# A change to a kernel

A Trainium2 kernel in raw Bass. Each change is traced through the code before it is run; then its result is given, and at the end why.

## The inputs

From the reference program:

~~~python
D_MODEL = 1024
BATCH = 1
SEQ = 256
DEPTH = 1
N_HEADS_ATTN = 8
HEAD_DIM = 64
ROPE_DIM = HEAD_DIM // 4
ROPE_THETA = 500000.0
N_HEADS_IDX = 8
IDX_DIM = 64
TOPK_MAX = 256
Q_BLOCK = 128
N_POOL_GROUPS = 4
POOL_GROUP_DIM = 64
POOL_WINDOWS = (2, 4, 8, 16)
N_MEM = 256
N_HEADS_MEM = 4
N_BRANCHES = 3
N_EXPERTS = 32
TOP_K = 4
D_EXPERT = D_MODEL
SWIGLU_ALPHA = 1.702
SWIGLU_LIMIT = 7.0
MOE_BLOCK = 128
EPS = 1e-6
ATTN_W = N_HEADS_ATTN * HEAD_DIM
POOL_W = N_POOL_GROUPS * POOL_GROUP_DIM
MEM_W = N_HEADS_MEM * HEAD_DIM
IDXQ_W = N_HEADS_IDX * IDX_DIM
IN_SPLITS = (ATTN_W, ATTN_W, ATTN_W, IDXQ_W, IDX_DIM, N_HEADS_IDX, POOL_W, MEM_W)
IN_W = sum(IN_SPLITS)
kernel_name = "hybrid_dsa_pool_memory_moe_block"
_drawn_inputs = setup_inputs
def setup_inputs(seed: int = 0) -> dict:
    key = jax.random.key(seed)
    ks = jax.random.split(key, 24)
    f32 = jnp.float32
    L = DEPTH
    def nrm(k, shape, fan_in):
        return jax.random.normal(k, shape, f32) * (fan_in ** -0.5)
    def gain(k, shape):
        return 1.0 + 0.05 * jax.random.normal(k, shape, f32)
    def bias(k, shape, s=0.02):
        return s * jax.random.normal(k, shape, f32)
    return {
        "x": jax.random.normal(ks[0], (BATCH, SEQ, D_MODEL), f32),
        "mem": jax.random.normal(ks[1], (BATCH, N_MEM, D_MODEL), f32),
        "norm_mix_g": gain(ks[2], (L, D_MODEL)),
        "w_in": nrm(ks[3], (L, D_MODEL, IN_W), D_MODEL),
        "w_gate": nrm(ks[4], (L, D_MODEL, N_BRANCHES * D_MODEL), D_MODEL),
        "b_gate": bias(ks[5], (L, N_BRANCHES * D_MODEL)),
        "w_proj_attn": nrm(ks[6], (L, ATTN_W, D_MODEL), ATTN_W),
        "w_proj_pool": nrm(ks[7], (L, POOL_W, D_MODEL), POOL_W),
        "w_proj_mem": nrm(ks[8], (L, MEM_W, D_MODEL), MEM_W),
        "pool_w_group": nrm(ks[9], (L, N_POOL_GROUPS, POOL_GROUP_DIM, POOL_GROUP_DIM), POOL_GROUP_DIM),
        "pool_scale": gain(ks[10], (L, POOL_W)),
        "mem_norm_g": gain(ks[11], (L, D_MODEL)),
        "w_mem_kv": nrm(ks[12], (L, D_MODEL, 2 * MEM_W), D_MODEL),
        "w_out": nrm(ks[13], (L, D_MODEL, D_MODEL), D_MODEL),
        "norm_ffn_g": gain(ks[14], (L, D_MODEL)),
        "w_router": nrm(ks[15], (L, D_MODEL, N_EXPERTS), D_MODEL),
        "b_router": bias(ks[16], (L, N_EXPERTS), 0.01),
        "w_up": nrm(ks[17], (L, N_EXPERTS, D_MODEL, 2 * D_EXPERT), D_MODEL),
        "b_up": bias(ks[18], (L, N_EXPERTS, 2 * D_EXPERT)),
        "w_down": nrm(ks[19], (L, N_EXPERTS, D_EXPERT, D_MODEL), D_EXPERT),
        "b_down": bias(ks[20], (L, N_EXPERTS, D_MODEL)),
        "norm_final_g": gain(ks[21], (D_MODEL,)),
    }
def setup_inputs(seed=0):
    import zlib
    import numpy as np
    out = dict(_drawn_inputs(seed))
    spreads = {}
    factors = {'b_gate': 3.714, 'mem_norm_g': 3.436, 'b_up': 5.587, 'b_down': 6.378}
    for name, (base, spread) in spreads.items():
        noise = np.random.default_rng([zlib.crc32(name.encode()), seed]).standard_normal(out[name].shape)
        drawn = base * np.exp(spread * noise) if base else spread * noise
        out[name] = __import__('jax').numpy.asarray(drawn.astype(out[name].dtype))
    for name, factor in factors.items():
        out[name] = (out[name] * factor).astype(out[name].dtype)
    return out
~~~

## The kernel

This version passes the check below. Parts that the changes do not touch are left out, as marked.

~~~python
from contextlib import ExitStack
import concourse.bass as bass
from concourse import mybir
F32 = mybir.dt.float32
BF16 = mybir.dt.bfloat16
F32R = mybir.dt.float32r
I32 = mybir.dt.int32
ALU = mybir.AluOpType
ACT = mybir.ActivationFunctionType
AX = mybir.AxisListType
P = 128
S = 256
B = S // P
D = 1024
KC = D // P
M = 256
HEADS = 8
IHEADS = 8
MHEADS = 4
MPAIRS = MHEADS // 2
PAIRS = (MHEADS + HEADS) // 2
HD = 64
# ... lines 23 to 26 left out
NE = 32
TOP = 4
FE = 1024
EPS = 1e-6
# ... lines 31 to 37 left out
C_Q, C_K, C_V, C_IQ, C_IK, C_IW, C_U, C_QM = 0, 512, 1024, 1536, 2048, 2112, 2120, 2376
IN_W = 2632
A_W = C_QM - C_IK
# ... lines 41 to 45 left out
FRONT = ["A", "IQ", "Q", "K", "V", "QM", "KV", "G0", "G1", "G2", "G3", "G4", "G5", "PA", "PPM", "O0", "O1"]
UP_W = 2 * FE
UP_CHUNKS = D // P
DOWN_W = 2 * D
DOWN_SLOTS = FE // P // 2
DOWN0 = UP_CHUNKS * UP_W
RING_W = DOWN0 + DOWN_SLOTS * DOWN_W
PIECE_W = 2 * UP_W
UP_PIECES = UP_CHUNKS // 2
# ... lines 55 to 60 stand in the diff
assert UP_W == DOWN_W and NE % GROUP == 0 and LOOP * PIECES == WSLOTS
UNITS = [(name, "rows", j) for name in ("A", "IQ", "Q", "K", "V") for j in range(KC // 2)]
UNITS += [("QM", "cols", c) for c in range(2)]
UNITS += [(f"G{g}", "cols", c) for g in range(6) for c in range(4)]
UNITS += [("P", "cols", f) for f in range(D // P)]
UNITS += [(f"O{hf}", "rows", j) for hf in range(2) for j in range(KC // 2)]
P_UNIT = UNITS.index(("P", "cols", 0))
O_UNIT = UNITS.index(("O0", "rows", 0))
assert FRONT.index("PPM") == FRONT.index("PA") + 1 and FRONT.index("PA") % RING_SLOTS < RING_SLOTS - 1
XE_BANK, PUT_BANK, ACT_BANK, DOWN_BANK, XET_BANK = 2, 5, 0, 5, 2
SUM_BANKS = (3, 4, 6, 7)
# ... lines 72 to 75 left out
def psum_jobs():
    jobs = [("gains", "dve")]
    jobs += [(("xT", j), "dve") for j in range(4)]
    jobs += [(("A", b), "dve") for b in range(B)]
    jobs += [(("IQ", b), "act") for b in range(B)]
    jobs += [(("memT", j), "dve") for j in range(4)]
# ... lines 82 to 120 left out
def unit_read(u):
    name, kind, j = UNITS[u]
    if name in ("O0", "O1"):
        hf = int(name[1])
# ... lines 125 to 136 left out
def hybrid_layer_kernel(nc, x, mem, w_in, w_gate, w_proj_attn, w_proj_pool, w_proj_mem, gains, pool_w_group,
# ... lines 138 to 140 left out
    with ctx:
        def sb(name, shape, dt=F32):
            return ctx.enter_context(nc.sbuf_tensor(name, shape, dt))
        def sem(name):
            return ctx.enter_context(nc.semaphore(name))
# ... lines 146 to 156 left out
        h_s = sb("h_s", [P, B, D])
        xn_at = nc.sbuf_base + (-nc.sbuf_base) % 32
        xn_area = sb("xn_area", [P, B, D])
        xn_parts = nc.alloc_sbuf_tensor_at("xn_parts", [P, 8, S], F32R, offset=xn_at)
        def at(name, shape, offset, dt=F32):
# ... lines 162 to 165 left out
        gate_area = at("gate_area", [P, 3 * KC, S], gm_at)
# ... lines 167 to 169 left out
        mem_s = at("mem_s", [P, B, D], mem_at)
# ... lines 171 to 181 left out
        memT = at("memT", [P, KC, M], memT_at)
# ... lines 183 to 205 left out
        before = sb("before", [P, P], BF16)
# ... lines 207 to 213 left out
        st = sb("st", [P, 32])
        eps_s = sb("eps_s", [P, 1])
# ... lines 216 to 225 left out
        def view(area, start, *dims):
            n = 1
            for d in dims:
                n *= d
            flat = area[:].rearrange("p a b -> p (a b)") if len(area.shape) == 3 else area[:]
            flat = flat[:, start:start + n]
            if len(dims) == 2:
                return flat.rearrange("p (a b) -> p a b", a=dims[0])
            if len(dims) == 3:
                return flat.rearrange("p (a b c) -> p a b c", a=dims[0], b=dims[1])
            return flat
# ... lines 237 to 253 left out
        bias = view(ib_area, P + 2 * S, P + S)
# ... lines 255 to 262 left out
        pooledT = view(pT_s, 0, G // 2, S)
        relu_s = lg_s
        mix_t = view(memT, 0, 2, S)
        x2T = view(xn_area, 0, KC, S)
        b_rows = view(mem_s, 0, 512 + 256)
        b_split = [view(mem_s, 768 + 384 * i, 384).bitcast(BF16) for i in range(3)]
        b_part = misc[:, :].bitcast(BF16)
        wr_s = rope_t[:, :, :, :].rearrange("p a h r -> p (a h r)").rearrange("p (k e) -> p k e", e=NE)
        parts_T = view(gate_area, 2048, B, P)
        glu = view(gate_area, 2048, FE // 2)
        lin = view(gate_area, 2560, FE // 2)
        act_s = lin
        xeT = view(gate_area, 3072, KC // 2, P)
        actT = view(gate_area, 3584, KC // 2, P)
        put = rope_t[:, :, :, :].rearrange("p a h r -> p (a h r)").rearrange("p (b c) -> p b c", b=B)
        wslot = [ring[:, n * PIECE_W:(n + 1) * PIECE_W] for n in range(PIECES)]
        wslot += [view(qe_area, 0, PIECE_W), view(gm_area, 4096, PIECE_W), view(xv_area, 0, PIECE_W),
                  view(my_area, 0, PIECE_W), view(pl_area, 2 * S, PIECE_W), late_slot[:, :]]
        y_s = view(pT_s, 0, D // 2)
        xe_s = view(pT_s, 0, D // 2)
# ... lines 283 to 292 stand in the diff
        got_late = sem("got_late")
        got_router = sem("got_router")
        got_bias = sem("got_bias")
        bias_split = sem("bias_split")
        got_block = [sem(f"got_block{i}") for i in range(RING_SLOTS)]
        got_piece = [sem(f"got_piece{i}") for i in range(WSLOTS)]
# ... lines 299 to 310 left out
        inverse = sem("inverse")
        lin_ready = sem("lin_ready")
        squares = sem("squares")
        scaled = sem("scaled")
# ... lines 315 to 325 left out
        route_max = sem("route_max")
        route_exp = sem("route_exp")
        selected = sem("selected")
# ... lines 329 to 334 stand in the diff
        slots_ready = sem("slots_ready")
        put_ready = sem("put_ready")
        gathered = sem("gathered")
# ... lines 338 to 341 left out
        putT_ready = sem("putT_ready")
        glu_done = sem("glu_done")
        up_done = sem("up_done")
# ... lines 345 to 350 stand in the diff
        actT_ready = sem("actT_ready")
        y_ready = sem("y_ready")
        put_done = sem("put_done")
        stored = sem("stored")
        block = ctx.enter_context(nc.Block())
        def ring_block(n, cols):
            s = (n % RING_SLOTS) * RS
            return ring[:, s:s + KC * cols].rearrange("p (k n) -> p k n", n=cols)
        def rows(w):
            return w.rearrange("(k p) n -> p k n", p=P)
        def unit_views(u):
            name, kind, j = UNITS[u]
            cols = {"A": A_W, "QM": 256, "P": D}.get(name, 512)
            w = ring_block(FRONT.index("PA" if name == "P" else name), cols)
            src = w[:, 2 * j:2 * j + 2, :] if kind == "rows" else w[:, :, j * P:(j + 1) * P]
            k, n = src.shape[1], src.shape[2]
            hi, lo = (buf[:, 0:k * n] for buf in unit_buf[unit_place(u)])
            return src, hi.rearrange("p (k n) -> p k n", n=n), lo.rearrange("p (k n) -> p k n", n=n)
        def block_arrived(eng, name):
            n = FRONT.index(name)
            eng.wait_ge(got_block[n % RING_SLOTS], 16 * (n // RING_SLOTS + 1))
            return n
# ... lines 373 to 381 left out
        def _(sp):
            for b in range(B):
                sp.dma_start(h_s[:, b, :], x[0, b * P:(b + 1) * P, :]).then_inc(got_x[b], 16)
            win = rows(w_in[0])
            wgt = rows(w_gate[0])
            src = {"A": [(win[:, :, C_IK:C_QM], 0)], "IQ": [(win[:, :, C_IQ:C_IK], 0)], "Q": [(win[:, :, C_Q:C_K], 0)],
# ... lines 388 to 391 left out
            for g in range(6):
                src[f"G{g}"] = [(wgt[:, :, 512 * g:512 * (g + 1)], 0)]
            def turn_bias():
                sp.wait_ge(bias_split, 1)
                for i in range(3):
                    for q in range(4):
                        rows_of, row = slice(NE * q, NE * (q + 1)), slice(NE * i, NE * (i + 1))
                        sp.dma_start(b_part[row, 512 * q:512 * q + 512], b_split[i][rows_of, 0:512])\
                          .then_inc(got_parts, 16)
                        sp.dma_start(b_part[row, UP_W + 256 * q:UP_W + 256 * q + 256], b_split[i][rows_of, 512:768])\
                          .then_inc(got_parts, 16)
            for n, name in enumerate(FRONT):
                if name == "PA":
                    turn_bias()
                if n >= RING_SLOTS:
                    before_it = FRONT[n - RING_SLOTS]
                    if before_it in LAST_SPLIT:
                        sp.wait_ge(lo_ready, LAST_SPLIT[before_it])
                    else:
                        sp.wait_ge(bank_filled, LAST_USE[before_it])
                for ap, at in src[name]:
# ... lines 413 to 418 stand in the diff
                if name == "IQ":
                    sp.dma_start(mem_s[:], mem.rearrange("a (b p) d -> p (a b) d", p=P)).then_inc(got_mem, 16)
                if name == "K":
                    consts = [(iota[:], iota_c), (before_f[:], before_c), (causal[:], causal_c), (fold[:], expert_c),
# ... lines 423 to 425 left out
                              (br_s[:, 0, :], b_router.to_broadcast([P, NE])), (br_s[:, 1, :], b_router.to_broadcast([P, NE]))]
                    for dst, s in consts:
                        sp.dma_start(dst, s).then_inc(got_const, 16)
            def load(e, n, slot):
                if n < UP_PIECES:
# ... lines 431 to 437 stand in the diff
                    if last[q] == name:
                        load(0, q, q)
            sp.wait_ge(bank_filled, FILLED["o", PAIRS - 1])
            load(1, 0, 6)
            sp.wait_ge(act_emptied, EMPTIED["gate", 3 * KC - 1])
            load(1, 2, 8)
            load(1, 4, 10)
            sp.wait_ge(lo_ready, LAST_SPLIT["P"])
            load_over("PA")
            load_over("PPM")
            sp.wait_ge(bank_filled, FILLED["br", KC - 1, 2])
            load(0, 4, 4)
            sp.wait_ge(got_parts, 24 * 16)
            sp.wait_ge(merged_lo_ready, KC)
            load(1, 1, 7)
            for name in ("O0", "O1"):
                sp.wait_ge(lo_ready, LAST_SPLIT[name])
                load_over(name)
            assert unit_place(O_UNIT + 5) == 4 and unit_read(O_UNIT + 5)[0] == "unit_used"
            sp.wait_ge(unit_used, unit_read(O_UNIT + 5)[1])
            load(1, 3, 9)
            sp.wait_ge(bank_filled, FILLED["out", B - 1, 1])
            load(0, 5, 5)
            sp.wait_ge(bank_filled, FILLED["part", B - 1])
            load(1, 5, 11)
            def load_loop(n, g):
                for m in range(WSLOTS):
                    sp.wait_ge(piece_used, n * WSLOTS + (m - WSLOTS + 1))
                    load(g * LOOP + m // PIECES, m % PIECES, m)
            with sp.Fori(1, LOOPS) as g:
                load_loop(g, g)
            sp.wait_ge(route_done, 1)
            rounds = rounds_of(sp)
            with sp.If(rounds > 1):
                with sp.Fori(1, rounds) as r:
                    with sp.Fori(0, LOOPS) as g:
# ... lines 474 to 482 stand in the diff
        def _(pool):
            nc.gpsimd.memset(ones, 1.0).then_inc(ones_set, 1)
            for u in range(len(UNITS)):
                src, hi, lo = unit_views(u)
                pool.wait_ge(hi_ready, u + 1)
                nc.gpsimd.tensor_tensor(lo, src, hi.bitcast(F32), ALU.subtract).then_inc(lo_ready, 1)
        @block.scalar
        def _(act):
            own = [0]
            def link(ins):
                own[0] += 1
                ins.then_inc(act_own, 1)
                act.wait_ge(act_own, own[0])
            act.dma_start(ident[:], ident_c).then_inc(got_ident, 16)
            act.dma_start(graw[0:gains.shape[0], :], gains).then_inc(got_gains, 16)
            def squares_of(src, at, b, unused=None):
                return nc.scalar.activation(view(gate_area, 2048 + 1024 * b, D) if unused is None else unused, src[:, b, :],
                                            ACT.Square, accum_out=st[:, at + b:at + b + 1])
            def root(at):
                nc.scalar.activation(st[:, at + 4:at + 6], st[:, at:at + 2], ACT.Sqrt, bias=eps_s[:, 0:1],
                                     scale=1.0 / D).then_inc(squares, 1)
            def split(u):
                if u == O_UNIT:
                    act.wait_ge(bank_filled, FILLED["gate", 3 * KC - 1])
# ... lines 507 to 513 stand in the diff
                        block_arrived(act, UNITS[u][0])
                src, hi, _ = unit_views(u)
# ... lines 516 to 526 stand in the diff
            split(0)
            act.wait_ge(dve_emptied, EMPTIED["gains"])
            for j in range(4):
                t = empty(("xT", j))
                for c in range(2):
                    k = 2 * j + c
                    ins = nc.scalar.activation(xT_hi[:, k, :], t[:, c * S:(c + 1) * S], ACT.Copy, scale=gT[:, k:k + 1])
                ins.then_inc(xT_hi_ready, 1)
# ... lines 535 to 546 stand in the diff
                src_ap = t if part is None else part(t)
                nc.scalar.activation(dst, src_ap, ACT.Copy).then_inc(act_emptied, 1)
            def pair(t):
                return t.rearrange("p (c s) -> p c s", c=2)
            for b in range(B):
                copy(("IQ", b), iq_s[:, b, :])
            for u in range(11, 15):
                split(u)
# ... lines 555 to 559 left out
            for u in range(15, 19):
                split(u)
# ... lines 562 to 571 left out
            act.wait_ge(bank_filled, FILLED["memT", 3])
# ... lines 573 to 600 left out
            def exps(n):
# ... lines 602 to 604 left out
                for b in range(B):
# ... lines 606 to 609 left out
                    ins = nc.scalar.activation(p_s[:, n % 2, b * S:b * S + w], src_ap, ACT.Exp,
                                               bias=sm[:, n % 2, b:b + 1], scale=HD ** -0.5,
                                               accum_out=sm[:, n % 2, 2 + b:3 + b])
# ... lines 613 to 618 left out
            def copy_pT(n):
# ... lines 620 to 622 left out
                if n < MHEADS:
                    nc.scalar.activation(pT_s[:, n % 2, :], t, ACT.Copy).then_inc(act_emptied, 1)
                else:
                    nc.scalar.activation(pT_s[:, n % 2, 0:S + P], t[:, 0:S + P], ACT.Copy).then_inc(act_emptied, 1)
# ... lines 627 to 650 left out
            def copy_x2T(b, hf):
                t = empty(("x2T", b, hf))
                nc.scalar.activation(x2T[:, 4 * hf:4 * hf + 4, b * P:(b + 1) * P],
                                     t.rearrange("p (k s) -> p k s", k=4), ACT.Copy).then_inc(act_emptied, 1)
            copy_x2T(0, 0)
            copy_x2T(1, 0)
            for b in range(B):
                act.wait_ge(dve_emptied, EMPTIED["out", b, 0])
                nc.scalar.activation(unused[:, 0:512], h_s[:, b, 0:512], ACT.Square,
                                     accum_out=st[:, 16 + b:17 + b]).then_inc(first_squares, 1)
# ... lines 661 to 664 left out
            for b in range(B):
                nc.scalar.activation(parts_T[:, b, :], empty(("part", b))[:, 0:P], ACT.Copy).then_inc(act_emptied, 1)
# ... lines 667 to 672 left out
            def copy_gathered(i):
                act.wait_ge(gathered, i + 1)
                nc.scalar.activation(xe_s, psum[:, XE_BANK, :], ACT.Copy).then_inc(xe_copied, 1)
# ... lines 676 to 678 left out
            with act.Fori(0, rounds) as r:
                with act.Fori(0, NE // GROUP) as g:
                    for u in range(GROUP):
                        e = g * GROUP + u
                        i = r * NE + e
                        copy_gathered(i + 1)
                        act.wait_ge(glu_ready, i + 1)
                        nc.scalar.activation(psum[:, ACT_BANK, :], glu, ACT.Sigmoid, scale=ALPHA).then_inc(sig_ready, 1)
                        act.wait_ge(put_turned, i + 1)
                        nc.scalar.activation(putT[:], psum[:, PUT_BANK, 0:B * P].rearrange("p (b c) -> p b c", b=B),
                                             ACT.Copy).then_inc(putT_ready, 1)
                        for half in range(2):
                            qs = slice(2 * half, 2 * half + 2)
                            act.wait_ge(act_turned, 2 * i + 1 + half)
                            nc.scalar.activation(actT[:, qs, :],
                                                 psum[:, half, 2 * P * half:2 * P * (half + 1)].rearrange("p (q c) -> p q c", c=P),
                                                 ACT.Copy).then_inc(actT_ready, 1)
            nc.scalar.activation(warm[:], eps_s[:], ACT.Sqrt)
            for b in range(B):
                act.wait_ge(put_done, 2 * (b + 1))
                both = psum[:, SUM_BANKS[2 * b]:SUM_BANKS[2 * b] + 2, :].rearrange("p a n -> p (a n)")
                nc.scalar.activation(view(gate_area, 0, D), both, ACT.Square,
                                     accum_out=st[:, 24 + b:25 + b]).then_inc(last_squares, 1)
# ... lines 702 to 707 stand in the diff
            def link(ins):
                own[0] += 1
                ins.then_inc(dve_own, 1)
                dve.wait_ge(dve_own, own[0])
            nc.vector.memset(eps_s[:], EPS).then_inc(got_eps, 1)
            def inverse_rms(at, count):
                dve.wait_ge(squares, count)
                nc.vector.reciprocal(st[:, at + 6:at + 8], st[:, at + 4:at + 6]).then_inc(inverse, 1)
                dve.wait_ge(inverse, count)
            def scale_rows(dst, src, at, count):
                inverse_rms(at, count)
                for b in range(B):
                    nc.vector.tensor_scalar(dst[:, b, :], src[:, b, :], st[:, at + 6 + b:at + 7 + b], None, ALU.mult)\
                      .then_inc(scaled, 1)
# ... lines 722 to 730 stand in the diff
                for c in range(2):
                    k = 2 * j + c
                    ins = nc.vector.scalar_tensor_tensor(out=xT_lo[:, k, :], in0=t[:, c * S:(c + 1) * S],
# ... lines 734 to 740 stand in the diff
                nc.vector.tensor_copy(u_s[:, b, :], t[:, o:o + G * HD])
                nc.vector.tensor_copy(ik_s[:, b, 0:HD], t[:, 0:HD])
                nc.vector.tensor_copy(ik_s[:, b, HD:2 * HD], t[:, 0:HD])
                o = C_IW - C_IK
                nc.vector.tensor_scalar(iw_s[:, b, :], t[:, o:o + IHEADS], IHEADS ** -0.5, None, ALU.mult)\
                  .then_inc(dve_emptied, 1)
                dve.wait_ge(dve_emptied, EMPTIED["A", b])
            rotated = [0]
            def rotate(t, b, heads):
# ... lines 750 to 754 left out
                nc.vector.tensor_tensor(c, v[:, :, 0:ROPE], cc, ALU.mult)
                nc.vector.tensor_tensor(s[:, :, 0:HALF], v[:, :, HALF:ROPE], s1, ALU.mult)
                link(nc.vector.tensor_tensor(s[:, :, HALF:ROPE], v[:, :, 0:HALF], s2, ALU.mult))
                nc.vector.tensor_tensor(v[:, :, 0:ROPE], c, s, ALU.add).then_inc(roped, 1)
# ... lines 759 to 776 left out
            for h in range(IHEADS):
                dve.wait_ge(act_emptied, EMPTIED["idx", h])
                for b in range(B):
                    cols = slice(b * P, P + b * S)
# ... lines 781 to 792 left out
            def take_top(b, first, n):
                cols = slice(b * P, P + b * S)
# ... lines 795 to 826 left out
            def maxima(n):
# ... lines 828 to 832 left out
                else:
                    t = empty(("sc", n))
                    dve.wait_ge(exp_ready, n - 1)
                    for b in range(B):
                        cols = slice(b * P, P + b * S)
# ... lines 838 to 840 left out
                    for b in range(B):
                        cols = slice(b * P, P + b * S)
# ... lines 843 to 865 left out
            for m in range(PAIRS):
# ... lines 867 to 872 left out
                if m == 3:
                    dve.wait_ge(got_router, 16)
                    gain = gT[:, G2:G2 + KC].rearrange("p (k o) -> p k o", o=1).to_broadcast([P, KC, NE])
                    nc.vector.tensor_tensor(wr_s, wr_s, gain, ALU.mult).then_inc(router_scaled, 1)
# ... lines 877 to 884 left out
            for f in range(KC):
                t = []
                for i in range(3):
# ... lines 888 to 891 left out
                    if i == 1:
                        link(ins)
                        nc.vector.tensor_tensor(mix_t[:, 1, :], t[0], mix_t[:, 0, :], ALU.add)
                link(ins)
                nc.vector.tensor_tensor(t[0], t[2], mix_t[:, 1, :], ALU.add).then_inc(merged_ready, 1)
# ... lines 897 to 899 left out
            def residual(b, hf):
                t = empty(("out", b, hf))
                cols = slice(hf * 512, hf * 512 + 512)
                nc.vector.scalar_tensor_tensor(out=h_s[:, b, cols], in0=t, scalar=0.5, in1=h_s[:, b, cols],
                                               op0=ALU.mult, op1=ALU.add).then_inc(dve_emptied, 1)
                dve.wait_ge(dve_emptied, EMPTIED["out", b, hf])
# ... lines 906 to 908 left out
            for b in range(B):
                residual(b, 1)
                ins = nc.vector.scalar_tensor_tensor(out=unused[:, 512:1024], in0=h_s[:, b, 512:1024], scalar=1.0,
                                                     in1=h_s[:, b, 512:1024], op0=ALU.mult, op1=ALU.mult,
                                                     accum_out=st[:, 18 + b:19 + b])
# ... lines 914 to 920 stand in the diff
                                                     scalar=st[:, 22 + b:23 + b], in1=br_s[:, b, :], op0=ALU.mult,
                                                     op1=ALU.add)
            ins.then_inc(dve_emptied, 1)
# ... lines 924 to 926 left out
            link(ins)
            nc.vector.tensor_scalar(rsm[:, 0:B], rt8[:, :, TOP:TOP + 1].rearrange("p b o -> p (b o)"), -1.0, None, ALU.mult)\
# ... lines 929 to 932 left out
            link(ins)
            nc.vector.tensor_scalar(sel[:], rt_m[:, :, TOP:], (TAKEN - BIG) / 2, None, ALU.is_lt).then_inc(selected, 1)
            dve.wait_ge(selected, 1)
            def gather_columns(e, n):
                if n is not None:
# ... lines 938 to 944 left out
            nc.vector.scalar_tensor_tensor(out=posm[:, :, 0:NE], in0=pos, scalar=1.0, in1=sel[:], op0=ALU.add,
                                           op1=ALU.mult).then_inc(dve_emptied, 1)
# ... lines 947 to 960 left out
            nc.vector.reduce_max(rsm[:, 6:7], t[:, 0:NE], AX.X).then_inc(dve_emptied, 1)
# ... lines 962 to 967 left out
            def scale_turned(n):
                dve.wait_ge(xe_turned, n + 1)
                gain = g2T[:].rearrange("p (h q o) -> p q h o", h=2, o=1).to_broadcast([P, KC // 2, 2, SLOTS])
                nc.vector.tensor_tensor(xeT.rearrange("p q (h c) -> p q h c", h=2),
                                        psum[:, XET_BANK, :].rearrange("p (q h c) -> p q h c", q=KC // 2, h=2), gain,
                                        ALU.mult).then_inc(xe_ready, 1)
# ... lines 974 to 979 left out
            with dve.Fori(0, rounds) as r:
                with dve.Fori(0, NE // GROUP) as g:
                    for u in range(GROUP):
# ... lines 983 to 985 left out
                        for b in range(B):
                            nc.vector.tensor_scalar(put[:, b, :], iota[:], posm[:, b, bass.ds(e, 1)],
                                                    gts[:, b, bass.ds(e, 1)], ALU.is_equal, ALU.mult)
# ... lines 989 to 991 left out
                        nc.vector.tensor_scalar(glu, psum[:, 0, :], LIMIT, None, ALU.min).then_inc(glu_ready, 1)
                        dve.wait_ge(sig_ready, i + 1)
                        nc.vector.tensor_tensor(glu, glu, psum[:, ACT_BANK, :], ALU.mult).then_inc(gated, 1)
                        dve.wait_ge(up_done, i + 1)
                        for half in range(2):
                            cols = slice(half * (FE // 4), (half + 1) * (FE // 4))
                            nc.vector.tensor_scalar(lin[:, cols], psum[:, 1, cols], LIMIT, -LIMIT, ALU.min, ALU.max)\
# ... lines 999 to 1002 left out
                            nc.vector.scalar_tensor_tensor(out=act_s[:, cols], in0=lin[:, cols], scalar=1.0,
                                                           in1=glu[:, cols], op0=ALU.add, op1=ALU.mult).then_inc(act_ready, 1)
                        scale_turned(i + 1)
                        dve.wait_ge(piece_used, PIECES * (i + 1))
# ... lines 1007 to 1023 stand in the diff
                n = FILLED[name] - 1
                if n >= 8:
                    prev, who = JOBS[n - 8]
# ... lines 1027 to 1030 left out
            def keep_busy(t, count, tile=ident[:]):
                for _ in range(count):
                    nc.tensor.matmul(t[:, 3 * P:4 * P], tile, tile, start=True, stop=True)
            pe.wait_ge(ones_set, 1)
            keep_busy(psum[:, 7, :], 11, ones)
            pe.wait_ge(got_ident, 16)
            pe.wait_ge(got_gains, 16)
# ... lines 1038 to 1056 stand in the diff
                n_unit[0] += 1
                pe.wait_ge(lo_ready, u + 1)
                return unit_views(u)[1:]
            def three_passes(t, lhs, rhs, first, last):
                for n, (a, b) in enumerate(((0, 0), (0, 1), (1, 0))):
                    ins = nc.tensor.matmul(t, lhs[a], rhs[b], start=(first and n == 0), stop=(last and n == 2))
                return ins
            def project(name, cols):
                t = [fill((name, b)) for b in range(B)]
                for j in range(KC // 2):
                    if name == "A":
                        pe.wait_ge(dve_emptied, EMPTIED["xT", j])
                    hi, lo = next_unit()
                    for i in range(2):
                        k = 2 * j + i
                        for b in range(B):
                            s = slice(b * P, (b + 1) * P)
                            ins = three_passes(t[b][:, 0:cols], (xT_hi[:, k, s], xT_lo[:, k, s]),
                                               (hi[:, i, :], lo[:, i, :]), k == 0, k == KC - 1)
                            if k == KC - 1:
                                done(ins)
                    if j < KC // 2 - 1:
# ... lines 1079 to 1085 stand in the diff
                t = fill(("iqT", j))
                for c in range(2):
                    for b in range(B):
                        ins = nc.tensor.transpose(t[:, c * S + b * P:c * S + (b + 1) * P],
# ... lines 1090 to 1097 left out
            def causal_scores(t, qt, kt):
                parts = (slice(0, HD), slice(HD, P))
                for i, part in enumerate(parts):
                    nc.tensor.matmul(t[i][:, 0:P], qt[part, 0:P], kt[part, 0:P], start=True, stop=True)
                for i, part in enumerate(parts):
# ... lines 1103 to 1139 left out
            pe.wait_ge(dve_emptied, EMPTIED["memT", 3])
# ... lines 1141 to 1179 left out
            def attend(m):
                t = fill(("o", m))
                pe.wait_ge(act_emptied, EMPTIED["pT", 2 * m + 1])
                for s in range(2):
                    for i in range(2):
                        part = slice(HD * i, HD * (i + 1))
                        n = 2 * m + i
                        if m < MPAIRS:
                            v, cols = vm_s[:, s, n * HD:(n + 1) * HD], slice(0, S)
                        else:
                            v, cols = v_s[:, s, (n - MHEADS) * HD:(n - MHEADS + 1) * HD], slice(s * P, S)
# ... lines 1191 to 1239 left out
            def turn_h(b, hf):
                t = fill(("x2T", b, hf))
                pe.wait_ge(dve_emptied, EMPTIED["out", b, hf])
# ... lines 1243 to 1246 left out
            def logit_parts(b, hf):
                pe.wait_ge(act_emptied, EMPTIED["x2T", b, hf])
# ... lines 1249 to 1281 left out
            def begin_sum(b, hf):
                bank_free(SUM_BANKS[2 * b + hf])
                pe.wait_ge(dve_emptied, EMPTIED["out", b, hf])
# ... lines 1285 to 1308 left out
            def put_back(n, last=False):
                pe.wait_ge(y_ready, n + 1)
                pe.wait_ge(putT_ready, n + 1)
                for j in range(4):
                    b, hf = j // 2, j % 2
                    part = slice(hf * SLOTS, (hf + 1) * SLOTS)
                    ins = nc.tensor.matmul(psum[:, SUM_BANKS[j], :], putT[part, b, :], y_s[part, :], start=False, stop=last)
                    if last:
                        ins.then_inc(put_done, 1)
# ... lines 1318 to 1323 left out
            keep_busy(psum[:, 1, :], 3)
# ... lines 1325 to 1328 left out
            pe.wait_ge(route_done, 1)
            rounds = rounds_of(pe)
            def expert(i, m0, n_loop):
# ... lines 1332 to 1343 stand in the diff
                    if n == 1:
                        put_back(i)
                    if n == 2:
                        gather(i + 1)
                    w = piece(n)
                    for k in (2 * n, 2 * n + 1):
                        for c in range(2):
                            ins = up(w, k, c, k == 0)
# ... lines 1352 to 1357 stand in the diff
                        ins.then_inc(piece_used, 1)
                    else:
                        pe.wait_ge(put_ready, i + 1)
                    for lo, col in tiles:
                        at = col + FE * c
                        bias_ins = nc.tensor.matmul(psum[lo:lo + SLOTS, c, :], hot[0:96, :], b_part[0:96, at:at + 512],
                                                    start=False, stop=True)
                    bias_ins.then_inc(up_done if c == 1 else glu_done, 1)
                for b in range(B):
                    ins = nc.tensor.transpose(psum[:, PUT_BANK, b * P:(b + 1) * P], put[:, b, :], ident[:])
                ins.then_inc(put_turned, 1)
                def turn_act(half):
                    pe.wait_ge(act_ready, 2 * i + 1 + half)
                    for q in (2 * half, 2 * half + 1):
                        ins = nc.tensor.transpose(psum[:, half, q * P:(q + 1) * P], act_s[:, q * P:(q + 1) * P],
# ... lines 1373 to 1377 left out
                for n in range(DOWN_PIECES):
                    w = piece(UP_PIECES + n)
                    for q in range(4):
                        if n == 0 and q == 1:
# ... lines 1382 to 1387 stand in the diff
                                                   actT[:, q, n * SLOTS:(n + 1) * SLOTS], w[:, at:at + 512],
                                                   start=(n == 0 and q == 0), stop=(n == DOWN_PIECES - 1 and q == 3))
                        if n == 0 and q == 1:
                            for c in range(2):
                                at = UP_W + 512 * c
                                nc.tensor.matmul(psum[c * SLOTS:(c + 1) * SLOTS, DOWN_BANK, :], hot[0:96, :],
                                                 b_part[0:96, at:at + 512], start=False, stop=False)
                    ins.then_inc(piece_used, 1)
            with pe.Fori(0, rounds) as r:
                with pe.Fori(0, LOOPS) as g:
                    n_loop = r * LOOPS + g
                    for e in range(LOOP):
                        expert(n_loop * LOOP + e, e * PIECES, n_loop)
            put_back(NE * rounds, True)
def shape_constants():
    import numpy as np
    f = np.float32
    iota = np.tile(np.arange(1, SLOTS + 1, dtype=f), (P, P // SLOTS))
    before = np.triu(np.ones((P, P), f), 1)
    causal = np.where(np.arange(P)[None, :] <= np.arange(P)[:, None], f(0), f(-BIG)).astype(f)
# ... lines 1408 to 1411 left out
    t = np.arange(S)
    pool = np.zeros((S, G, S), f)
    for g, w in enumerate((2, 4, 8, 16)):
        lo = np.maximum(t + 1 - w, 0)
        inside = (t[:, None] >= lo[None, :]) & (t[:, None] <= t[None, :])
        pool[:, g, :] = inside / (t + 1 - lo)[None, :] - (t[:, None] == t[None, :])
    expert = np.tile(np.eye(NE, dtype=f), (P // NE, 1))
    return {"ident": np.eye(P, dtype=f), "iota": iota, "before": before, "causal": causal, "rope": rope,
            "pool": pool, "expert": expert}
_INS = ["x", "mem", "w_in", "w_gate", "w_proj_attn", "w_proj_pool", "w_proj_mem", "gains", "pool_w_group", "w_mem_kv",
        "w_out", "w_router", "b_router", "w_up", "b_up", "w_down", "b_down", "norm_final_g",
        "c_ident", "c_iota", "c_before", "c_causal", "c_rope", "c_pool", "c_expert"]
def kernel(**inputs):
    import numpy as np
# ... lines 1426 to 1428 left out
    data = {k: np.ascontiguousarray(v) for k, v in inputs.items()}
    data["gains"] = np.concatenate([data[k].reshape(-1, P) for k in
                                    ("norm_mix_g", "mem_norm_g", "pool_scale", "b_gate",
# ... lines 1432 to 1438 stand in the diff
        data["c_" + k] = v
    arrays, args = {}, []
    for name in _INS:
        a = data[name]
        arrays[f"in_{name}"] = a
        args.append(nc.dram_tensor(f"in_{name}", a.shape, mybir.dt.from_np(a.dtype), kind="ExternalInput").ap())
    args.append(nc.dram_tensor("out_0", (1, S, D), F32, kind="ExternalOutput").ap())
# ... lines 1446 to 1448 left out
~~~

## The check

Each version is built for the chip and then run in the instruction-level simulator with its race detector on. The run must end, and the outputs must be finite and agree with the reference within bounds. A version can fail by a data race, a semaphore race, a deadlock, NaN or inf, wrong values, a read of memory that it has not written, or a refusal by the build. The simulator fills memory that was never written with NaN and refuses most reads of bytes that still belong to an earlier tile.

## Change 1, to the kernel above

~~~diff
--- before.py
+++ after.py
@@ -55,6 +55,7 @@
 DOWN_PIECES = DOWN_SLOTS // 2
 PIECES = UP_PIECES + DOWN_PIECES
 WSLOTS = 12
+HALVED = (PIECES + UP_PIECES - 1, WSLOTS - 1)
 GROUP = 8
 LOOP = 2
 LOOPS = NE // LOOP
@@ -283,10 +284,13 @@
         unused = xe_s.bitcast(BF16)
         gf_bc = wslot[WSLOTS - PIECES][:, 0:D]
         fin = mem_s
+        weighted_sum = view(wslot[WSLOTS - PIECES], D, B, D)
         psum = ctx.enter_context(nc.psum_tensor("psum", [P, 8, 512], F32))
         got_x = [sem(f"got_x{b}") for b in range(B)]
         got_mem = sem("got_mem")
         got_gains = sem("got_gains")
+        got_first = sem("got_first")
+        half_squares = sem("half_squares")
         got_ident = sem("got_ident")
         got_rope = sem("got_rope")
         got_const = sem("got_const")
@@ -329,6 +333,8 @@
         weighted = sem("weighted")
         last_squares = sem("last_squares")
         g_final = sem("g_final")
+        second_final = sem("second_final")
+        sum_weighted = sem("sum_weighted")
         route_done = sem("route_done")
         dve_own = sem("dve_own")
         act_own = sem("act_own")
@@ -345,6 +351,7 @@
         piece_used = sem("piece_used")
         glu_ready = sem("glu_ready")
         gated = sem("gated")
+        got_rest = [sem(f"got_rest{n}") for n in range(2)]
         sig_ready = sem("sig_ready")
         act_ready = sem("act_ready")
         act_turned = sem("act_turned")
@@ -413,6 +420,9 @@
                     k, cols = ap.shape[1], ap.shape[2]
                     s = (n % RING_SLOTS) * RS + at
                     dst = ring[:, s:s + k * cols].rearrange("p (k n) -> p k n", n=cols)
+                    if name == "A":
+                        sp.dma_start(dst[:, 0:KC // 2, :], ap[:, 0:KC // 2, :]).then_inc(got_first, 16)
+                        dst, ap = dst[:, KC // 2:KC, :], ap[:, KC // 2:KC, :]
                     sp.dma_start(dst, ap).then_inc(got_block[n % RING_SLOTS], 16)
                 if name == "A":
                     sp.dma_start(rope[:], rope_c.rearrange("(b p) c -> p b c", p=P)).then_inc(got_rope, 16)
@@ -431,7 +441,13 @@
                     src_w = w_up[bass.ds(e, 1), n, :, :].rearrange("a p n -> (a p) n")
                 else:
                     src_w = w_down[bass.ds(e, 1), n - UP_PIECES, :, :].rearrange("a p n -> (a p) n")
-                sp.dma_start(wslot[slot], src_w).then_inc(got_piece[slot], 16)
+                if slot in HALVED:
+                    mid = PIECE_W // 2
+                    sp.dma_start(wslot[slot][:, 0:mid], src_w[:, 0:mid]).then_inc(got_piece[slot], 16)
+                    sp.dma_start(wslot[slot][:, mid:PIECE_W], src_w[:, mid:PIECE_W])\
+                      .then_inc(got_rest[HALVED.index(slot)], 16)
+                else:
+                    sp.dma_start(wslot[slot], src_w).then_inc(got_piece[slot], 16)
             last = {n % RING_SLOTS: name for n, name in enumerate(FRONT)}
             def load_over(name):
                 for q in range(RING_SLOTS):
@@ -474,9 +490,9 @@
                         load_loop(r * LOOPS + g, g)
             sp.wait_ge(glu_done, NE * rounds)
             sp.dma_start(gf_bc, norm_final_g.to_broadcast([P, D])).then_inc(got_late, 16)
-            for n in range(2 * B):
+            for i, n in enumerate((0, 2, 3)):
                 b, cols = n // 2, slice(n % 2 * 512, n % 2 * 512 + 512)
-                sp.wait_ge(g_final, n + 1)
+                sp.wait_ge(g_final, i + 1)
                 sp.dma_start(out[0, b * P:(b + 1) * P, cols], fin[:, b, cols]).then_inc(stored, 16)
             sp.wait_ge(stored, 16 * 2 * B)
         @block.gpsimd
@@ -507,7 +523,11 @@
                 elif u >= UNIT_SLOTS:
                     which, value = unit_read(u - UNIT_SLOTS)
                     act.wait_ge({"unit_used": unit_used, "bank_filled": bank_filled}[which], value)
-                if u == 0 or UNITS[u][0] != UNITS[u - 1][0]:
+                if u == 0:
+                    act.wait_ge(got_first, 16)
+                elif u == 2:
+                    block_arrived(act, "A")
+                elif UNITS[u][0] != UNITS[u - 1][0]:
                     if UNITS[u][0] == "P":
                         both_arrived(act)
                     else:
@@ -516,11 +536,14 @@
                 nc.scalar.activation(hi, src, ACT.Copy).then_inc(hi_ready, 1)
             act.wait_ge(got_eps, 1)
             nc.scalar.activation(warm[:], eps_s[:], ACT.Sqrt)
-            for b in range(B):
-                act.wait_ge(got_x[b], 16)
-                ins = squares_of(h_s, 0, b)
-            link(ins)
-            root(0)
+            act.wait_ge(got_x[0], 16)
+            link(squares_of(h_s, 0, 0))
+            nc.scalar.activation(st[:, 4:5], st[:, 0:1], ACT.Sqrt, bias=eps_s[:, 0:1], scale=1.0 / D).then_inc(squares, 1)
+            act.wait_ge(got_x[1], 16)
+            link(nc.scalar.activation(view(gate_area, 3072, D // 2), h_s[:, 1, 0:D // 2], ACT.Square,
+                                      accum_out=st[:, 1:2]))
+            act.wait_ge(half_squares, 2)
+            nc.scalar.activation(st[:, 5:6], st[:, 1:2], ACT.Sqrt, bias=st[:, 3:4], scale=1.0 / D).then_inc(squares, 1)
             def empty(name):
                 act.wait_ge(bank_filled, FILLED[name])
                 return bank(name)
@@ -535,12 +558,13 @@
                 if j == 1 or j == 2:
                     split(j)
             split(3)
-            split(4)
+            for u in range(4, 7):
+                split(u)
             act.wait_ge(got_mem, 16)
             squares_of(mem_s, 8, 0)
             link(squares_of(mem_s, 8, 1))
             root(8)
-            for u in range(5, 11):
+            for u in range(7, 11):
                 split(u)
             def copy(name, dst, part=None):
                 t = empty(name)
@@ -702,6 +726,12 @@
                 act.wait_ge(last_squares, b + 1)
                 nc.scalar.activation(st[:, 28 + b:29 + b], st[:, 24 + b:25 + b], ACT.Sqrt, bias=eps_s[:, 0:1],
                                      scale=1.0 / D).then_inc(squares, 1)
+            act.wait_ge(inverse, 5)
+            act.wait_ge(sum_weighted, 2)
+            nc.scalar.activation(fin[:, 0, 512:1024], weighted_sum[:, 0, 512:1024], ACT.Copy, scale=st[:, 30:31])\
+              .then_inc(second_final, 1)
+            act.wait_ge(second_final, 1)
+            act.dma_start(out[0, 0:P, 512:1024], fin[:, 0, 512:1024]).then_inc(stored, 16)
         @block.vector
         def _(dve):
             own = [0]
@@ -722,9 +752,23 @@
             def empty(name):
                 dve.wait_ge(bank_filled, FILLED[name])
                 return bank(name)
+            dve.wait_ge(got_x[1], 16)
+            nc.vector.scalar_tensor_tensor(out=view(gate_area, 3584, D // 2), in0=h_s[:, 1, D // 2:D], scalar=1.0,
+                                           in1=h_s[:, 1, D // 2:D], op0=ALU.mult, op1=ALU.mult,
+                                           accum_out=st[:, 2:3]).then_inc(half_squares, 1)
+            dve.wait_ge(half_squares, 1)
+            nc.vector.tensor_scalar(st[:, 3:4], st[:, 2:3], 1.0 / D, EPS, ALU.mult, ALU.add).then_inc(half_squares, 1)
             t = empty("gains")
             nc.vector.tensor_copy(gT[:, 0:gains.shape[0]], t[:, 0:gains.shape[0]]).then_inc(dve_emptied, 1)
-            scale_rows(xn_area, h_s, 0, 1)
+            for hf in range(2):
+                cols = slice(hf * (D // 2), (hf + 1) * (D // 2))
+                for b in range(B):
+                    if hf == 0:
+                        dve.wait_ge(squares, b + 1)
+                        nc.vector.reciprocal(st[:, 6 + b:7 + b], st[:, 4 + b:5 + b]).then_inc(inverse, 1)
+                        dve.wait_ge(inverse, b + 1)
+                    nc.vector.tensor_scalar(xn_area[:, b, cols], h_s[:, b, cols], st[:, 6 + b:7 + b], None, ALU.mult)\
+                      .then_inc(scaled, 1)
             for j in range(4):
                 t = empty(("xT", j))
                 dve.wait_ge(xT_hi_ready, j + 1)
@@ -734,7 +778,7 @@
                                                          scalar=gT[:, k:k + 1], in1=xT_hi[:, k, :].bitcast(F32),
                                                          op0=ALU.mult, op1=ALU.subtract)
                 ins.then_inc(dve_emptied, 1)
-            scale_rows(mem_s, mem_s, 8, 2)
+            scale_rows(mem_s, mem_s, 8, 3)
             for b in range(B):
                 t = empty(("A", b))
                 o = C_U - C_IK
@@ -914,7 +958,7 @@
                 link(ins)
             dve.wait_ge(first_squares, B)
             nc.vector.tensor_tensor(st[:, 16:18], st[:, 16:18], st[:, 18:20], ALU.add).then_inc(sums_ready, 1)
-            inverse_rms(16, 3)
+            inverse_rms(16, 4)
             t = empty("logits")
             for b in range(B):
                 ins = nc.vector.scalar_tensor_tensor(out=rt[:, b, TOP:], in0=t[:, b * NE:(b + 1) * NE],
@@ -1007,17 +1051,29 @@
                         nc.vector.tensor_copy(y_s, psum[:, DOWN_BANK, :]).then_inc(y_ready, 1)
                 nc.vector.tensor_scalar(posm[:], posm[:], -float(SLOTS), None, ALU.add).then_inc(dve_own, 1)
                 dve.wait_ge(dve_own, link_base + r + 1)
-            for b in range(B):
-                dve.wait_ge(squares, 4 + b)
+            dve.wait_ge(got_late, 16)
+            def weigh(n):
+                b, cols = n // 2, slice(n % 2 * 512, n % 2 * 512 + 512)
+                dve.wait_ge(put_done, n + 1)
+                nc.vector.tensor_tensor(weighted_sum[:, b, cols], psum[:, SUM_BANKS[n], :], gf_bc[:, cols], ALU.mult)\
+                  .then_inc(sum_weighted, 1)
+            def last_inverse(b):
+                dve.wait_ge(squares, 5 + b)
                 nc.vector.reciprocal(st[:, 30 + b:31 + b], st[:, 28 + b:29 + b]).then_inc(inverse, 1)
-                dve.wait_ge(inverse, 4 + b)
-                dve.wait_ge(put_done, 2 * (b + 1))
-                dve.wait_ge(got_late, 16)
-                for hf in range(2):
-                    cols = slice(hf * 512, hf * 512 + 512)
-                    nc.vector.scalar_tensor_tensor(out=fin[:, b, cols], in0=psum[:, SUM_BANKS[2 * b + hf], :],
-                                                   scalar=st[:, 30 + b:31 + b], in1=gf_bc[:, cols], op0=ALU.mult,
-                                                   op1=ALU.mult).then_inc(g_final, 1)
+                dve.wait_ge(inverse, 5 + b)
+            def final(n):
+                b, cols = n // 2, slice(n % 2 * 512, n % 2 * 512 + 512)
+                dve.wait_ge(sum_weighted, n + 1)
+                nc.vector.tensor_scalar(fin[:, b, cols], weighted_sum[:, b, cols], st[:, 30 + b:31 + b], None, ALU.mult)\
+                  .then_inc(g_final, 1)
+            for n in range(3):
+                weigh(n)
+            last_inverse(0)
+            final(0)
+            weigh(3)
+            last_inverse(1)
+            final(2)
+            final(3)
         @block.tensor
         def _(pe):
             def fill(name):
@@ -1038,19 +1094,20 @@
             t = fill("gains")
             n = gains.shape[0]
             done(nc.tensor.transpose(t[:, 0:n], graw[0:n, :], ident[0:n, 0:n]))
-            def transposes(kind, src, count_sem, count):
+            def transposes(kind, src, needs):
                 for j in range(4):
                     t = fill((kind, j))
                     for c in range(2):
                         k = 2 * j + c
                         for b in range(B):
-                            if j == 0 and c == 0 and count_sem is not None:
-                                pe.wait_ge(count_sem, count + b)
+                            if (k, b) in needs:
+                                pe.wait_ge(scaled, needs[k, b])
                             ins = nc.tensor.transpose(t[:, c * S + b * P:c * S + (b + 1) * P],
                                                       src[:, b, k * P:(k + 1) * P], ident[:])
                     done(ins)
             keep_busy(psum[:, 7, :], 9)
-            transposes("xT", xn_area, scaled, 1)
+            transposes("xT", xn_area, {(0, 0): 1, (0, 1): 2, (4, 0): 3, (4, 1): 4})
+            keep_busy(psum[:, 7, :], 4)
             n_unit = [0]
             def next_unit():
                 u = n_unit[0]
@@ -1079,7 +1136,7 @@
                         ins.then_inc(unit_used, 1)
             project("A", A_W)
             project("IQ", 512)
-            transposes("memT", mem_s, scaled, 3)
+            transposes("memT", mem_s, {(0, 0): 5, (0, 1): 6})
             project("Q", 512)
             pe.wait_ge(roped, 4)
             for j in range(2):
@@ -1332,12 +1389,15 @@
                 def piece(n):
                     pe.wait_ge(got_piece[m0 + n], 16 * (n_loop + 1))
                     return wslot[m0 + n]
+                def rest(n):
+                    if m0 + n in HALVED:
+                        pe.wait_ge(got_rest[HALVED.index(m0 + n)], 16 * (n_loop + 1))
                 pe.wait_ge(xe_ready, i + 1)
                 tiles = ((0, 0), (SLOTS, 512))
                 def up(w, k, c, start):
                     lhsT = xeT[:, k % 4, (k // 4) * SLOTS:(k // 4 + 1) * SLOTS]
                     for lo, col in tiles:
-                        at = k % 2 * UP_W + col + FE * c
+                        at = k % 2 * FE + 2 * FE * c + col if k >= UP_CHUNKS - 2 else k % 2 * UP_W + col + FE * c
                         ins = nc.tensor.matmul(psum[lo:lo + SLOTS, c, :], lhsT, w[:, at:at + 512], start=start, stop=False)
                     return ins
                 for n in range(UP_PIECES - 1):
@@ -1352,6 +1412,8 @@
                     ins.then_inc(piece_used, 1)
                 w = piece(UP_PIECES - 1)
                 for c in range(2):
+                    if c == 1:
+                        rest(UP_PIECES - 1)
                     for k in (UP_CHUNKS - 2, UP_CHUNKS - 1):
                         ins = up(w, k, c, False)
                     if c == 1:
@@ -1382,6 +1444,8 @@
                             turn_act(1)
                         if n == 0 and q == 2:
                             pe.wait_ge(actT_ready, 2 * i + 2)
+                        if q == 2:
+                            rest(UP_PIECES + n)
                         for c in range(2):
                             at = q * D + 512 * c
                             ins = nc.tensor.matmul(psum[c * SLOTS:(c + 1) * SLOTS, DOWN_BANK, :],
@@ -1432,7 +1496,9 @@
                                      "norm_ffn_g")])
     data["norm_final_g"] = data["norm_final_g"].reshape(1, D)
     up = data["w_up"].reshape(NE, UP_PIECES, 2, P, UP_W)
-    data["w_up"] = np.ascontiguousarray(up.transpose(0, 1, 3, 2, 4)).reshape(NE, UP_PIECES, P, PIECE_W)
+    up = np.ascontiguousarray(up.transpose(0, 1, 3, 2, 4))
+    up[:, UP_PIECES - 1] = up[:, UP_PIECES - 1].reshape(NE, P, 2, 2, FE).transpose(0, 1, 3, 2, 4).reshape(NE, P, 2, UP_W)
+    data["w_up"] = up.reshape(NE, UP_PIECES, P, PIECE_W)
     down = data["w_down"].reshape(NE, DOWN_PIECES, 4, P, D)
     data["w_down"] = np.ascontiguousarray(down.transpose(0, 1, 3, 2, 4)).reshape(NE, DOWN_PIECES, P, PIECE_W)
     for k, v in shape_constants().items():
~~~

### Trace

1. The diff, hunk by hunk.
 - `HALVED` is new: with `UP_PIECES` 4 and `DOWN_PIECES` 2, `PIECES` is 6, so it is (9, 11).
 - `weighted_sum` views `wslot[6]`. Semaphores `got_first`, `half_squares`, `second_final`, `sum_weighted` and two `got_rest` are added.
 - Block A loads in two DMAs, and slots 9 and 11 load in halves.
 - SP stores quarters 0, 2 and 3; ACT scales and stores quarter 1.
 - `split` waits on `got_first` at u=0 and on the block at u=2. Splits 5 and 6 move before `got_mem`.
 - The x row statistics separate per b, with half of b=1 squared on DVE. Scaling runs by column halves.
 - `squares`, `inverse` and `scaled` thresholds move.
 - The DVE tail becomes `weigh`, `last_inverse`, `final`, on banks 3, 4, 6, 7.
 - PE: `needs` map, four `keep_busy` matmuls on bank 7, `rest`, and a new index in `up`.
 - Host: the last up piece is permuted.

2. Host layout against `up`. `up[:, 3]` has shape (NE, P, 2, 2048). It is reshaped to (k, c, FE) and transposed to (c, k, FE), so an element sits at c·2048 + k·1024 + col. The kernel reads `k % 2 * FE + 2 * FE * c + col` for k = 6, 7: c=0, k=7, col=512 gives 1536..2047; c=1, k=6 gives 2048; c=1, k=7, col=512 gives 3584..4095. These match. Pieces with k below 6 keep both old layout and old index. The even expert's slot 3 is not halved but receives the same permuted data, and the index depends on k alone, so it matches too.

3. Do the halves arrive before use? `mid` is 2048. In slot 9, c=0 reads only 0..2047, covered by `piece(3)`; `rest(3)` precedes c=1. In slot 11 (m0=6, n=1), q=0,1 read columns 0..2047 and `rest(5)` comes at q=2. Trip 0 waits 16, trip 1 waits 32, trip 15 waits 256. Could a reload overtake a wait? Reloading slot 9 in loop n waits `piece_used` ≥ 12n−2, which is the tenth use of the previous loop, incremented after `rest`. Slot 11 waits 12n, its own last use. Both close.

4. Block A. `got_first` covers chunks 0..3 and units 0 and 1 read those. Unit 2 starts at chunk 4 and calls `block_arrived(act, "A")`, which waits `got_block[0]` ≥ 16, met only by the second DMA. Pool reads follow `hi_ready`, issued after ACT's waits.

5. Can moving splits 5 and 6 before `got_mem` deadlock? At worst they wait for PE to consume A units. PE needs `EMPTIED["xT", j]`, and DVE needs `xT_hi_ready`, which ACT issues in the loop before split(4). DVE waits for mem statistics only after the xT jobs. `project("A")` needs no mem data. No cycle appears; `unit_read` is partly left out.

6. Row statistics. ACT squares b=0 with `link`, then takes the root, so `squares` is 1. It squares 0..511 of b=1 into `st[:, 1:2]`. DVE squares 512..1023 into `st[:, 2:3]`, waits `half_squares` 1, forms x/D + EPS in `st[:, 3:4]` and reaches 2. ACT waits 2 and computes sqrt(st1/D + st3), the old formula. Scratch: ACT uses 2048..3583 of `gate_area`, DVE 3584..4095; ACT wrote all of 2048..4095 before. `squares_of(mem_s, 8, 1)` later writes 3072..4095: does it race with DVE's junk output? ACT waited `half_squares` 2 first, so it is ordered. DVE needs only `got_x[1]`, so ACT's wait ends.

7. Counts. `squares`: x 1 and 2, mem 3, ffn 4, final 5 and 6. The waits are `b + 1`, 3, 4 and `5 + b`. `inverse` runs 1, 2, 3, 4, 5, 6 and its waits agree. `scaled`: 1 and 2 for the low half, 3 and 4 for the high half, 5 and 6 for mem. `needs` asks 1, 2 at k=0 and 3, 4 at k=4, whose columns start at 512; mem asks 5 and 6. All match in the printed lines.

8. Scaling the high half of `xn_area` now overlaps ACT writing `xT_hi`. Do they share bytes? ACT already wrote `xT_hi` chunks 0 and 1 while PE could still be reading the next columns of `xn_area`, with no wait between them. Aliasing would cross there: chunks 0 and 1 cover 512 flat elements, which are k=0..3 of b=0. The passing version therefore fixes them as apart. The declaration is left out.

9. `keep_busy(psum[:, 7, :], 4)` writes columns 384..511 of bank 7. Jobs 0..6 are gains, four xT and two A, so bank 7 belongs first to IQ b=0, filled later by the same engine. ACT reads it after `FILLED`. Closed.

10. Tail memory. `weighted_sum` is columns 1024..3071 of slot 6, beside `gf_bc` at 0..1023, inside 4096. PE's last reads of slot 6 precede its `put_done` increments, and matmuls complete in order. DVE waits `put_done` n+1. The gf load waits `glu_done` for all experts, after piece 0 is spent; DVE waits `got_late` 16. `gf_bc` arrives by an SP DMA, which the Trainium skill says cannot cast, so the slot is plain F32.

11. Tail order. DVE raises `sum_weighted` 1, 2, 3, then `inverse` 5, `final(0)`, weigh 4, `inverse` 6, `final(2)`, `final(3)`. ACT waits `inverse` 5 and `sum_weighted` 2, reads quarter 1 and `st[:, 30:31]`, writes `fin[:, 0, 512:]`, waits `second_final`, stores. SP's `g_final` 1, 2, 3 match quarters 0, 2, 3. `stored` gets 4·16 = 64, and SP waits for exactly 64. No partial wait exists on that shared semaphore.

12. PSUM in the tail. DVE's `weigh(0)` starts at `put_done` 1 and reads bank 3; `weigh(1)` reads bank 4. ACT waits `put_done` 2 and squares banks 3 and 4. Formerly DVE waited on `squares`, so the reads were serial. Now is there an order? No printed line gives one: both wait only on PE. They are two reads, so no bytes depend on order and every PE write precedes both. Yet the Trainium skill's PSUM page counts simultaneous ScalarE and VectorE reads of one bank and quadrant as a collision, with wrong data on the chip. This is a genuine hardware hazard.

13. Does PE still write a bank being read? The last `put_back` writes 3, 4, 6, 7 in turn; `weigh(0)` reads 3 while PE writes 4. Each reader waits for its own bank's count, so there is no write against read.

14. Weighing. Indices, counts, initialisation and values all close. The riskiest new access is `weigh` reading `psum[:, SUM_BANKS[n], :]` beside ACT's squares; `dve.wait_ge(put_done, n + 1)` closes it against PE's writes, and nothing closes it against ACT's read. A race detector working on conflicting bytes has nothing to report between two reads; one that applies the chip's bank rule to reads would report B. The check names no read-against-read rule, so the forecast is a pass, with the bank conflict as the clear alternative.

Verdict before the run: it passes the check (chance of passing: 64 in 100).

### Result

The version failed with a data race.

~~~text
PsumBankConflict: PSUM bank conflict (core 0): Activation READ(psum) and the earlier DVE READ(psum) both use PSUM bank 3, partitions 0-31, and nothing orders them: the earlier instruction is DVE instruction #734 and engine Activation is only synchronized with DVE instructions through #732.
Prior Instruction I-2321 : DVE TensorTensor wait:S[put_done]>=1 out=[dt.float32@qe_area_set+1024:[[4096, 128], [1, 512]]] in=[dt.float32@psum_set+1536:[[4096, 128], [1, 512]], dt.float32@qe_area_set:[[4096, 128], [1, 512]]] op=AluOpType.mult  update:S[sum_weighted]++1
Current Instruction I-1227 : ACT Activation wait:S[put_done]>=2 out=[dt.float32@gate_area_60_set:[[6144, 128], [1, 1024]], dt.float32@st_set+24:[[32, 128], [1, 1]]] in=[dt.float32@psum_set+1536:[[4096, 128], [1, 1024]], 0, 1, 0] func=ActivationFunctionType.Square  update:S[last_squares]++1
~~~

## Trying a fix

Steps 12 and 14 found it: the Activation square I-1227 reads bank 3 unordered against DVE #734, the first `weigh`. Banks 4, 6 and 7 repeat it. Waiting for `sum_weighted` at `2 * (b + 1)` before each square orders all four and leaves `weigh` ahead of the statistics.

~~~diff
--- before.py
+++ after.py
@@ -721,4 +721,5 @@
             for b in range(B):
                 act.wait_ge(put_done, 2 * (b + 1))
+                act.wait_ge(sum_weighted, 2 * (b + 1))
                 both = psum[:, SUM_BANKS[2 * b]:SUM_BANKS[2 * b] + 2, :].rearrange("p a n -> p (a n)")
                 nc.scalar.activation(view(gate_area, 0, D), both, ACT.Square,
~~~

Counts 2 and 4 cover banks 3, 4 and 6, 7. The new risk is a cycle: `last_inverse(0)` needs only the first root, which needs two `weigh` calls already issued. `weigh(3)` comes before `last_inverse(1)`, so the second square gets its 4. Uncounted increments of `sum_weighted` follow the counted ones on DVE. A fault later in the tail could still be hidden, since the run stopped at the first square. Chance of passing: 87 in 100.

The patched version passed the check.

The run confirms that the added wait orders every bank that `weigh` and ACT's squares share, and that the counts end; the patched version was not run on a chip. The patch cures the fault. It gives up the overlap of each square with `weigh` on its banks, and it holds the second square behind `final(0)` and `weigh(3)`. Calling `weigh(3)` before `last_inverse(0)` is another place to work on.

## Why change 1 failed

The rule that decides the case is in the Trainium skill's PSUM page: two engines on one bank and quadrant need an order between them, read against read included. The page measured the error and mostly wrong reader data when the streams overlapped, so results on a chip would be at risk whenever these reads overlap.

Before the change, `dve.wait_ge(squares, 4 + b)` protected them: ACT had finished squaring row block b before DVE read its banks.

The trace in hindsight. Step 12 reached the exact place: "No printed line gives one: both wait only on PE", and it recalled that simultaneous ScalarE and VectorE reads collide. The fault is in what it and step 14 did with that. Step 12 said "They are two reads, so no bytes depend on order", although the skill page it then cited says that overlapping readers get wrong data.

Step 14 then said "The check names no read-against-read rule" and forecast a pass. The check's wording does not spell out such a rule, but its detector applies the bank rule to reads, which step 14 had named only as the alternative. Step 12 noted that the old wait on `squares` had made the reads serial, and the loss of that wait should have decided the forecast.

The counts recount correctly: `squares` to 6, `inverse` to 6, `scaled` to 6, `stored` to 64. The first message also bears out step 10's placement of `weighted_sum`, float32 at offset 1024 of slot 6. The step's reason for F32, that an SP DMA cannot cast, was roundabout but reached the right type.

To carry over. When a change removes or moves a wait between two engines that access PSUM, list every bank and quadrant that both touch in that span. Require an order between the two accesses, by a semaphore between the engines or through a third one, even if both only read.
